# A change to a kernel

A Trainium2 kernel in raw Bass. Each change is traced through the code before it is run; then its result is given, and at the end why.

## The inputs

From the reference program:

~~~python
D_MODEL = 1024
BATCH = 1
SEQ = 256
DEPTH = 2
CHUNK = 64
N_LEFT_CHUNKS = 8
BAND = (N_LEFT_CHUNKS + 1) * CHUNK
HEAD_DIM = 64
N_HEADS_A = 8
N_HEADS_B = 8
A_W = N_HEADS_A * HEAD_DIM
B_W = N_HEADS_B * HEAD_DIM
MIX_W = A_W + B_W
REL_CLIP = 256
Q_BLOCK = 128
LRU_WIDTH = D_MODEL
LRU_BLOCKS = 4
LRU_BLOCK_W = LRU_WIDTH // LRU_BLOCKS
CONV_WIDTH = 4
LRU_C = 8.0
D_FF = -(-(8 * D_MODEL) // (3 * 256)) * 256
RMS_EPS = 1e-6
N_ATTN_LAYERS = (DEPTH + 1) // 2
N_REC_LAYERS = DEPTH // 2
N_ATTN_HEADS = D_MODEL // HEAD_DIM
N_DIFF_HEADS = N_ATTN_HEADS // 4
DIL_GROUPS = ((128, 1), (512, 4), (2048, 16))
HEADS_PER_DIL = (N_ATTN_HEADS - N_DIFF_HEADS) // len(DIL_GROUPS)
N_DIL_HEADS = HEADS_PER_DIL * len(DIL_GROUPS)
DIL_WIDTH = N_DIL_HEADS * HEAD_DIM
DIFF_QK_DIM = HEAD_DIM // 2
DIFF_QK_WIDTH = N_DIFF_HEADS * 2 * DIFF_QK_DIM
DIFF_V_WIDTH = N_DIFF_HEADS * HEAD_DIM
ATTN_IN_WIDTH = 3 * DIL_WIDTH + 2 * DIFF_QK_WIDTH + DIFF_V_WIDTH
BLOCK = 128
HGRN_HEADS = 8
def setup_inputs(seed=0):
    out = dict(first_inputs(seed))
    for name, value in second_inputs(seed + 1).items():
        if name != "x":
            out[name + "_2"] = value
    return out
def setup_inputs(seed=0):
    import zlib
    import numpy as np
    out = dict(_drawn_inputs(seed))
    spreads = {}
    factors = {'rg_b_a': 8.0,
     'rg_b_i': 8.0,
     'attn_norm_2': 7.052,
     'dil_q_gain_2': 8.0,
     'dil_k_gain_2': 8.0,
     'diff_q_gain_2': 4.808,
     'diff_k_gain_2': 5.316,
     'diff_lambda_q2_2': 5.207,
     'diff_lambda_k2_2': 3.546,
     'diff_out_gain_2': 5.576,
     'ffn_norm_2': 3.454,
     'hgrn_norm_2': 4.36,
     'hgrn_lb_logits_2': 3.228,
     'hgrn_out_gain_2': 3.561,
     'moe_norm_2': 3.072}
    for name, (base, spread) in spreads.items():
        noise = np.random.default_rng([zlib.crc32(name.encode()), seed]).standard_normal(out[name].shape)
        drawn = base * np.exp(spread * noise) if base else spread * noise
        out[name] = __import__('jax').numpy.asarray(drawn.astype(out[name].dtype))
    for name, factor in factors.items():
        out[name] = (out[name] * factor).astype(out[name].dtype)
    return out
~~~

## The kernel

This version passes the check below. Parts that the changes do not touch are left out, as marked.

~~~python
from contextlib import ExitStack
import concourse.bass as bass
from concourse import mybir
P = 128
D = 1024
SEQ = 256
KT = D // P
TT = SEQ // P
HD = 64
KEYS = P + SEQ
N_HEADS_A = 8
N_HEADS_B = 8
CHUNK = 64
REL_CLIP = 256
D_FF = 2816
CHUNKS_FF = (D_FF + 511) // 512
# ... lines 17 to 25 left out
NE = 8
# ... lines 27 to 31 left out
MASKED = 1e30
NS = 7
# ... lines 34 to 41 left out
AX = mybir.AxisListType
def build(nc, a, out):
    ctx = ExitStack()
    with ctx:
        def sb(name, shape, dt=F32):
            return ctx.enter_context(nc.sbuf_tensor(name, shape, dt))
        def sem(name):
            return ctx.enter_context(nc.semaphore(name))
# ... lines 50 to 57 left out
        ps = ctx.enter_context(nc.psum_tensor("ps", [P, 8, 512], F32))
# ... lines 59 to 66 left out
        XN = page(2).rearrange("p (t d) -> p t d", t=TT)
        HT = page(1).rearrange("p (k t) -> p k t", k=KT)
# ... lines 69 to 72 left out
        gpre = sb("gpre", [P, D])
# ... lines 74 to 76 left out
        ident = sb("ident", [P, P])
        ones128 = sb("ones128", [P, P])
        ones64 = sb("ones64", [P, P])
        ones32 = sb("ones32", [P, P])
        before = sb("before", [P, P])
# ... lines 82 to 84 left out
        dist = sb("dist", [P, 4, KEYS])
# ... lines 86 to 89 left out
        epscol = sb("epscol", [P, 2])
        sumsq = sb("sumsq", [P, 32])
        rstd = sb("rstd", [P, 32])
        neg_max = sb("neg_max", [P, 2, 16])
# ... lines 94 to 96 left out
        wrouter = sb("wrouter", [P, KT, NE])
# ... lines 98 to 131 left out
        landed = [sem(f"landed{s}") for s in range(NS)]
        x_in = [sem(f"x_in{t}") for t in range(TT)]
        rows_in = sem("rows_in")
# ... lines 135 to 140 stand in the diff
        ident_ok = sem("ident_ok")
        dist_ok = sem("dist_ok")
        mask_ok = sem("mask_ok")
        bias_ok = sem("bias_ok")
# ... lines 145 to 159 left out
        s_evac = sem("s_evac")
# ... lines 161 to 233 left out
        E_plan = project(E_w_in, several("F", 2304, 2) + several("H", 2816, 1) + several("F", 0, 6) + several("H", 1536, 3))
# ... lines 235 to 240 left out
        class Steps:
            def __init__(self, eng, s):
                self.eng, self.s, self.n = eng, s, 0
            def link(self, ins):
                self.n += 1
                ins.then_inc(self.s, 1)
                self.eng.wait_ge(self.s, self.n)
# ... lines 248 to 269 left out
        norm_gains = [("norm_mix_pre", 0), ("norm_ffn_pre", 0), ("norm_mix_pre", 1), ("norm_ffn_pre", 1),
# ... lines 271 to 284 left out
        def norm_sums(act, k, t):
            if k:
                act.wait_ge(s_x, 2 * (k - 1) + t + 1)
            else:
                act.wait_ge(x_in[t], 16)
            nc.scalar.activation(unread[:, t, :], X[:, t, :], ACT.Square, scale=float(D) ** -0.5,
                                 accum_out=sumsq[:, 2 * k + t:2 * k + t + 1]).then_inc(s_ss, 1)
# ... lines 292 to 301 left out
        def norm_gpsimd(pool, step, k, t):
            if 1 <= k <= 4:
                m = k - 1
                c = 16 + 4 * m + 2 * t
                pool.wait_ge(s_yss, 4 * m + 2 * t + 2)
                step.link(nc.gpsimd.tensor_scalar(sumsq[:, c:c + 1], sumsq[:, c:c + 1], sumsq[:, c + 1:c + 2], EPS, ALU.add, ALU.add))
                nc.gpsimd.tensor_tensor(rstd[:, 16 + 2 * m + t:17 + 2 * m + t], sumsq[:, c:c + 1], halves[:, 0:1],
                                        ALU.pow).then_inc(s_yrstd, 1)
            c = 2 * k + t
            pool.wait_ge(s_ss, c + 1)
            step.link(nc.gpsimd.tensor_scalar(sumsq[:, c:c + 1], sumsq[:, c:c + 1], EPS, None, ALU.add))
            nc.gpsimd.tensor_tensor(rstd[:, c:c + 1], sumsq[:, c:c + 1], halves[:, 0:1], ALU.pow).then_inc(s_rstd, 1)
        has_post = lambda k: 1 <= k <= 4
        def post_gain(dve, k, t):
# ... lines 316 to 318 left out
            for h in (1, 0):
# ... lines 320 to 322 left out
                nc.vector.tensor_tensor(XN[:, t, d], Y[:, t, d], gpost[:, d], ALU.mult).then_inc(s_yg, 1)
        def residual(dve, k, t):
            m = k - 1
            if has_post(k):
# ... lines 327 to 329 left out
                nc.vector.scalar_tensor_tensor(X[:, t, :], XN[:, t, :], rstd[:, c:c + 1], X[:, t, :],
                                               ALU.mult, ALU.add).then_inc(s_x, 1)
            else:
                dve.wait_ge(*y_done(m, t))
# ... lines 334 to 340 stand in the diff
                nc.vector.scalar_tensor_tensor(XN[:, t, d], X[:, t, d], rstd[:, c:c + 1], gpre[:, d],
                                               ALU.mult, ALU.mult).then_inc(s_xn, 1)
        def norm_low(dve, k, t):
# ... lines 344 to 346 left out
                return
            for h in range(2):
# ... lines 349 to 354 stand in the diff
                for kt in range(4):
                    mm = nc.tensor.transpose(ps[:, 4 + 2 * t + h, kt * P:(kt + 1) * P],
                                             XN[:, t, (4 * h + kt) * P:(4 * h + kt + 1) * P], ident[:, :])
# ... lines 358 to 405 left out
        def by_columns(pe, u, bank, fs=(0, 1), ts=(0, 1)):
# ... lines 407 to 423 left out
        def by_tokens(pe, u, bank, ts=(0, 1)):
# ... lines 425 to 454 left out
        def unit_tensor(pe, plan, j, banks, part=None):
# ... lines 456 to 462 left out
            bank = ps[:, banks[j], :]
# ... lines 464 to 497 left out
        def ffn_tensor(pe, n):
# ... lines 499 to 527 left out
            def turn(c, t, bank):
                pe.wait_ge(s_v, count_ff(n, c, t))
                for f in range(width_ff(c) // P):
                    mm = nc.tensor.transpose(ps[:, bank + t, f * P:(f + 1) * P], whole[:, t, f * P:(f + 1) * P], ident[:, :])
                mm.then_inc(s_ft, 1)
# ... lines 533 to 589 left out
        def ffn_scalar(act, n):
# ... lines 591 to 597 left out
            def high(c, t):
# ... lines 599 to 602 left out
                bank = ps[:, (0 if c == CHUNKS_FF - 1 else 2) + t, 0:w]
# ... lines 604 to 618 left out
        def ffn_vector(dve, n):
# ... lines 620 to 627 left out
            def low(c, t):
                dve.wait_ge(s_hh, count_ff(n, c, t))
                w = width_ff(c)
                bank = ps[:, (0 if c == CHUNKS_FF - 1 else 2) + t, 0:w]
# ... lines 632 to 653 left out
        def setup_gpsimd(pool, step):
            nc.gpsimd.iota(disti[:, 0:P], [[-1, P]], base=0, channel_multiplier=1)
            nc.gpsimd.iota(disti[:, P:], [[-1, SEQ]], base=P, channel_multiplier=1)
            nc.gpsimd.iota(distm[:, :], [[1, 3 * CAP]], base=0, channel_multiplier=0)
            nc.gpsimd.memset(ones128[:, :], 1.0)
            nc.gpsimd.memset(stickmask[:, :], 0.0)
            nc.gpsimd.memset(causal[:, :, :], 1.0)
            nc.gpsimd.memset(restart[:, :], 1.0)
            step.link(nc.gpsimd.memset(scores_T[:, :, :, :], 0.0))
            nc.gpsimd.tensor_copy(iota_j[:, :], distm[:, :]).then_inc(const_ok, 1)
            pool.wait_ge(const_ok, 1)
            for q in range(2):
                step.link(nc.gpsimd.affine_select(out=causal[64 * q:64 * q + 64], in_=causal[64 * q:64 * q + 64],
                                                  compare_op=ALU.is_ge, fill=0.0, base=0, pattern=[[0, 2], [1, CHUNK]],
                                                  channel_multiplier=-1))
            nc.gpsimd.memset(restart[:, :].rearrange("p (c t) -> p c t", t=CHUNK)[:, :, 0:1], 0.0)
            nc.gpsimd.affine_select(out=before[:, :], in_=ones128[:, :], compare_op=ALU.is_gt, fill=0.0, base=0,
                                    pattern=[[1, P]], channel_multiplier=-1)
            keys_select(stickmask, ALU.is_gt, 0, 1, -MASKED).then_inc(mask_ok, 1)
# ... lines 673 to 727 left out
        def params_last(dve, step):
# ... lines 729 to 736 left out
            nc.vector.tensor_scalar(neg_lam, neg_lam, -LAM_INIT, None, ALU.add).then_inc(params_ok, 1)
# ... lines 738 to 741 left out
        def setup_ln(act):
            act.wait_ge(exp_par, 2)
            nc.scalar.activation(e24, e24, ACT.Ln, bias=1.0).then_inc(exp_par, 1)
        QK = page(3, 2).rearrange("p (f t) -> p f t", t=SEQ)
# ... lines 746 to 750 left out
        A_bias = page(8, 2)[:, 0:8 * KEYS].rearrange("p (h k) -> p h k", h=8)
# ... lines 752 to 755 left out
        A_banks = (0, 1, 2, 3) + (0, 1) * 4
        A_head = lambda n: n + 8 if n < 8 else n - 8
# ... lines 758 to 763 stand in the diff
            def scores(m):
                pair_ = (2 * m, 2 * m + 1)
                pe.wait_ge(s_evac, (2, 2, 4, 4, 8, 8, 10, 10)[m])
# ... lines 767 to 777 left out
            def turn(m):
                for n in (2 * m, 2 * m + 1):
                    if n < 8:
                        pe.wait_ge(a_w, n // 4 + 1)
                    else:
                        pe.wait_ge(a_pn, n // 4 - 1)
                    if n >= 2:
                        pe.wait_ge(a_pt, n - 1)
                    if n == 8:
                        pe.wait_ge(s_evac, 12)
                    for c in range(3):
                        mm = nc.tensor.transpose(ps[:, A_turn_bank(n), c * P:(c + 1) * P],
                                                 A_sc[n // 4][:, n % 4, c * P:(c + 1) * P], ident[:, :])
                    mm.then_inc(a_t, 1)
            def values(m):
                pe.wait_ge(a_pt, 2 * m + 2)
                if m >= 2:
                    pe.wait_ge(a_ot, m - 1)
                if m == 4:
                    pe.wait_ge(s_evac, 12)
                for t in range(TT):
                    for n in (2 * m, 2 * m + 1):
                        g = A_head(n)
                        o = ps[HD * (n % 2):HD * (n % 2) + HD, 2 + m % 2, :]
                        mm = nc.tensor.matmul(o[:, t * P:SEQ], V[:, t, g * HD:(g + 1) * HD],
                                              A_pt[:, n % 2, t * SEQ:SEQ + t * P], start=(t == 0), stop=(t == 1))
                        if t:
                            mm.then_inc(a_pv, 1)
# ... lines 806 to 843 left out
        def A_scalar(act, step):
# ... lines 845 to 867 left out
            def exps(b):
                act.wait_ge(a_mx, b - 1)
                c0 = 4 * (b - 2)
                for i in range(4):
                    for t, c in enumerate((slice(0, P), slice(P, KEYS))):
                        ins = nc.scalar.activation(A_sc[b][:, i, c], A_sc[b][:, i, c], ACT.Exp,
                                                   bias=neg_max[:, t, c0 + i:c0 + i + 1],
                                                   accum_out=sums[:, t, c0 + i:c0 + i + 1])
                ins.then_inc(a_e, 1)
            def turned(n):
# ... lines 878 to 880 left out
                nc.scalar.activation(A_pt[:, n % 2, :], ps[:, A_turn_bank(n), 0:KEYS], ACT.Copy).then_inc(a_pt, 1)
# ... lines 882 to 906 left out
                turned(2 * m), turned(2 * m + 1)
            highs_to(act, A_out[3][0] + 1)
# ... lines 909 to 916 stand in the diff
                for n in ns:
                    dve.wait_ge(a_s, n + 1)
                    nc.vector.tensor_tensor(A_sc[n // 4][:, n % 4, :], ps[:, 4 + n % 2, 0:KEYS], stickmask[:, :],
                                            ALU.add).then_inc(a_sc, 1)
            def biased(*ns):
                for n in ns:
# ... lines 923 to 926 left out
                    nc.vector.tensor_tensor(sc[:, n % 4, P:KEYS], ps[:, 4 + n % 2, P:KEYS], A_bias[:, g, P:KEYS][:, ::-1],
                                            ALU.add).then_inc(a_sc, 1)
# ... lines 929 to 933 left out
            def softplus(b):
                dve.wait_ge(a_ln, b + 1)
                nc.vector.scalar_tensor_tensor(A_na, A_sc[b], 0.0, A_na, ALU.max, ALU.add).then_inc(a_sp, 1)
# ... lines 937 to 943 left out
            def log_weights(b):
                dve.wait_ge(a_cum, b + 1)
                nc.vector.tensor_tensor(A_sc[b], A_sc[b], A_na, ALU.subtract).then_inc(a_d, 1)
            def maxima(b):
# ... lines 948 to 950 left out
                nc.vector.tensor_reduce(neg_max[:, 1, c], A_sc[b][:, :, P:KEYS], AX.X, ALU.max, negate=True).then_inc(a_mx, 1)
# ... lines 952 to 967 left out
            stick_sums(0)
            stick_scores(6)
# ... lines 970 to 975 stand in the diff
            biased(9)
            stick_sums(1)
# ... lines 978 to 1042 left out
        def R_scalar(act, step):
            norm_scalar(act, 2)
            for j in range(4):
                act.wait_ge(*used(R_plan[j][1]))
                for f in range(2):
                    ins = nc.scalar.activation(R_xc[:, 2 * j + f, :], ps[:, j, f * SEQ:(f + 1) * SEQ], ACT.Identity,
                                               bias=column("conv_b", 2 * j + f),
                                               scale=column("conv_w", TAPS * KT + 2 * j + f))
                ins.then_inc(r_x, 1)
            for h in range(2):
                for j in range(4 * h, 4 * h + 4):
                    act.wait_ge(*gates_done(j))
                    bank = ps[:, 4 + j % 4, :]
# ... lines 1056 to 1070 left out
        def R_vector(dve, step):
            norm_vector(dve, 2)
            for u in range(4):
                dve.wait_ge(r_x, u + 1)
                for k in (2, 1, 0):
                    late = TAPS - k
                    for f in range(2):
                        v = R_xc[:, 2 * u + f, late:]
                        ins = nc.vector.scalar_tensor_tensor(v, ps[:, u, f * SEQ:(f + 1) * SEQ - late],
# ... lines 1080 to 1101 left out
            for n in range(4):
                dve.wait_ge(r_h, n + 1)
                dve.wait_ge(s_evac, R_plan[4 + n][2] + 1)
# ... lines 1105 to 1107 left out
        E_sc = [page(i)[:, c:c + 3 * KEYS].rearrange("p (n k) -> p n k", n=3) for i, c in ((7, 0), (8, 0), (2, 0), (9, 2 * KEYS))]
        E_pt = page(9)[:, 0:2 * KEYS].rearrange("p (n k) -> p n k", n=2)
        E_sq = page(10).rearrange("p (n k) -> p n k", k=512)
        E_rs = page(11).rearrange("p (n k) -> p n k", k=512)
        e_sq, e_nn, e_rt, e_inv, e_qn, e_s, e_sc, e_mx, e_e, e_r, e_pn, e_t, e_pt, e_pv, e_ot = (
            sem("e_" + n) for n in ("sq", "nn", "rt", "inv", "qn", "s", "sc", "mx", "e", "r", "pn", "t", "pt", "pv", "ot"))
        E_banks = (0, 1, 2, 3) + (0, 1) * 4
        heads_of = lambda x: [12 + x] if x < 4 else [x - 4, x, x + 4]
# ... lines 1116 to 1127 stand in the diff
            first_tokens(pe, 4, first_units(E_plan, 4))
            pe.wait_ge(const_ok, 2)
            def half(j, part):
# ... lines 1131 to 1141 stand in the diff
                for n in range(2):
                    m = 2 * x + n
                    if m >= 2:
                        pe.wait_ge(e_sc, m - 1)
# ... lines 1146 to 1150 left out
                    nc.tensor.matmul(ps[:, E_score_bank(m), P:KEYS], QK[r, fq, P:SEQ], QK[r, fk, :], start=True, stop=True,
                                     tile_position=(r0, 0)).then_inc(e_s, 1)
            def pair_scores(p):
                x, n = pair_of(p)
# ... lines 1155 to 1167 stand in the diff
            def turned_weights(c, weights):
                if c >= 2:
                    pe.wait_ge(e_pt, c - 1)
                for b in range(3):
                    mm = nc.tensor.transpose(ps[:, 6 + c % 2, b * P:(b + 1) * P], weights[:, b * P:(b + 1) * P], ident[:, :])
                mm.then_inc(e_t, 1)
            def turn(x):
                pe.wait_ge(e_pn, x + 1)
                turned_weights(x, E_sc[x][:, 0, :])
            def pair_turn(p):
                x, n = pair_of(p)
                pe.wait_ge(e_pn, x + 2)
                for i in range(2):
                    turned_weights(pair_head(p) + i, E_sc[x % 4 + i][:, n, :])
            def values(x):
                head = 12 + x
# ... lines 1184 to 1189 stand in the diff
                nc.tensor.matmul(o[:, P:SEQ], V[:, 1, head * HD:(head + 1) * HD], E_pt[:, x % 2, SEQ:KEYS],
                                 start=False, stop=True).then_inc(e_pv, 1)
            def pair_values(p):
                x, n = pair_of(p)
                head = heads_of(x)[n]
# ... lines 1195 to 1201 stand in the diff
                    for i in range(2):
                        v = V[:, t, (head + i) * HD:(head + i + 1) * HD]
                        mm = nc.tensor.matmul(ps[HD * i:HD * i + HD, 2 + p % 2, t * P:SEQ], v, E_pt[:, i, t * SEQ:SEQ + t * P],
                                              start=(t == 0), stop=(t == 1))
                        if t:
                            mm.then_inc(e_pv, 1)
# ... lines 1208 to 1211 left out
            half(6, 0), scores(0)
            half(6, 1), scores(1), sum_squares(4)
            half(7, 0), turn(0)
            half(7, 1), values(0), scores(2), sum_squares(5)
            half(8, 0), turn(1)
# ... lines 1217 to 1237 stand in the diff
        def E_scalar(act, step):
            norm_scalar(act, 4)
            def squares(i):
                if i < 8:
                    act.wait_ge(s_evac, E_plan[E_norm_unit[i]][2] + 1)
                else:
                    act.wait_ge(e_ot, 4)
                if i >= 4:
                    act.wait_ge(e_nn, i - 3)
                nc.scalar.activation(E_sq[:, i % 4, :], E_rows(i), ACT.Square).then_inc(e_sq, 1)
            def evac(j):
# ... lines 1249 to 1252 left out
                else:
                    c0 = 768 if j == 2 else 256 * (j - 9)
                    unit_scalar(act, E_plan, j, E_banks, V[:, :, c0:c0 + 256])
            def root(i):
# ... lines 1257 to 1263 stand in the diff
                sc = E_sc[x % 4]
                for t, c in enumerate(tile_cols):
# ... lines 1266 to 1270 left out
            def turned(c):
# ... lines 1272 to 1274 left out
                nc.scalar.activation(E_pt[:, c % 2, :], ps[:, 6 + c % 2, 0:KEYS], ACT.Copy).then_inc(e_pt, 1)
            def output(x):
                head = 12 + x
                r = slice(HD * (head % 2), HD * (head % 2) + HD)
                act.wait_ge(e_pv, x + 1)
                nc.scalar.activation(OT[r, head // 2, :], ps[r, 3, 0:SEQ], ACT.Copy).then_inc(e_ot, 1)
            def pair_output(p):
                x, n = pair_of(p)
                act.wait_ge(e_pv, pair_head(p) + 2)
                nc.scalar.activation(OT[:, heads_of(x)[n] // 2, :], ps[:, 2 + p % 2, 0:SEQ], ACT.Copy).then_inc(e_ot, 1)
# ... lines 1285 to 1310 left out
            evac(10)
            output(3)
# ... lines 1313 to 1326 stand in the diff
            dve.wait_ge(const_ok, 2)
            def normalise(i):
                dve.wait_ge(e_rt, i + 1)
                nc.vector.reciprocal(E_rs[:, i % 4, :], E_rs[:, i % 4, :]).then_inc(e_inv, 1)
                dve.wait_ge(e_inv, i + 1)
                nc.vector.scalar_tensor_tensor(E_rows(i), E_rows(i), E_gain[i], E_rs[:, i % 4, :], ALU.mult,
                                               ALU.mult).then_inc(e_qn, 1)
            def biased(x):
                sc = E_sc[x]
                for n in range(2):
                    m = 2 * x + n
                    dve.wait_ge(e_s, m + 1)
                    nc.vector.scalar_tensor_tensor(sc[:, n, :], dist[:, 3, :], -slope_of(12 + x), ps[:, E_score_bank(m), 0:KEYS],
                                                   ALU.mult, ALU.add).then_inc(e_sc, 1)
                dve.wait_ge(e_sc, 2 * x + 2)
                k = 2 * x
# ... lines 1343 to 1362 stand in the diff
                k = 2 * x
                if x < 4:
                    step.link(nc.vector.reciprocal(sums[:, :, k:k + 2], sums[:, :, k:k + 2]))
                    step.link(nc.vector.tensor_scalar(sums[:, :, k + 1:k + 2], sums[:, :, k + 1:k + 2], neg_lam, None, ALU.mult))
                    for t, c in enumerate(tile_cols):
                        ins = nc.vector.tensor_scalar(sc[:, 0, c], sc[:, 0, c], sums[:, t, k:k + 1], None, ALU.mult)
                    step.link(ins)
                    for t, c in enumerate(tile_cols):
                        ins = nc.vector.scalar_tensor_tensor(sc[:, 0, c], sc[:, 1, c], sums[:, t, k + 1:k + 2], sc[:, 0, c],
# ... lines 1372 to 1385 left out
            normalise(5)
            normalised(2)
            biased(3)
# ... lines 1389 to 1401 stand in the diff
        G_ls, G_mx, G_ad = (page(i).rearrange("p (u n) -> p u n", u=4) for i in (9, 10, 11))
        G_sq = page(5).rearrange("p (u n) -> p u n", u=4)
# ... lines 1404 to 1419 left out
        def G_tensor(pe):
            first_tokens(pe, 6, first_units(G_plan, 4))
            def half(j, part=None):
                unit_tensor(pe, G_plan, j, G_banks, part)
# ... lines 1424 to 1440 left out
            def states(h):
                pe.wait_ge(g_ks, h + 1)
                if h % 2 == 0:
                    pe.wait_ge(s_evac, G_evac(8 + h // 2))
# ... lines 1445 to 1464 left out
            def sum_squares(u):
                pe.wait_ge(g_sq, u + 1)
                if u == 0:
                    pe.wait_ge(g_at, HG)
                    pe.wait_ge(g_ks, HG)
                    pe.wait_ge(g_st, HG)
                nc.tensor.matmul(ps[:, G_norm_bank[u], :], ones128[:, :], G_sq[:, u, :], start=True, stop=True).then_inc(g_nn, 1)
# ... lines 1472 to 1489 left out
        def G_scalar(act, step):
# ... lines 1491 to 1501 left out
            for u in range(4):
                act.wait_ge(g_kk, u + 1)
                nc.scalar.activation(G_ad[:, u, :], G_ad[:, u, :], ACT.Exp).then_inc(g_ex2, 1)
                for f in (2 * u, 2 * u + 1):
                    nc.scalar.activation(G_k[:, f, :], G_ls[:, u, (f % 2) * SEQ:(f % 2 + 1) * SEQ], ACT.Exp,
                                         bias=ln_1lb[:, f:f + 1])
# ... lines 1508 to 1528 left out
            def keys(h):
# ... lines 1530 to 1567 left out
        def G_vector(dve, step):
# ... lines 1569 to 1606 left out
            def products(h):
# ... lines 1608 to 1613 left out
                for n, (x, y) in enumerate(((G_q, 0), (G_k, 1), (G_q, 3), (G_k, 2))):
                    ins = nc.vector.tensor_tensor(pr[:, n], x[:, h, :], e[:, y], ALU.mult)
# ... lines 1616 to 1627 left out
            def states(h):
# ... lines 1629 to 1633 left out
                nc.vector.scalar_tensor_tensor(st[:, 2], st[:, 1], G_dec[:, h, 2:3], ps[:, 6, 2 * P:3 * P],
                                               ALU.mult, ALU.add).then_inc(g_st, 1)
# ... lines 1636 to 1650 left out
            for u in range(4):
# ... lines 1652 to 1655 left out
                dve.wait_ge(s_evac, G_evac(12 + u))
                nc.vector.tensor_tensor(o, o, pair(G_g, u), ALU.mult).then_inc(g_y, 1)
        LOGIT, OH0, OH1, MASK, GATE, POS, TMP, CUM = (rt[:, n, :].rearrange("p (t e) -> p t e", t=TT) for n in range(8))
# ... lines 1659 to 1662 left out
        XNl = page_r(2).rearrange("p (t d) -> p t d", t=TT)
        XNh = page_r(7).rearrange("p (t d) -> p t d", t=TT)
# ... lines 1665 to 1667 left out
        M_y = page_r(5).rearrange("p (v d) -> p v d", v=2)
        M_sel = page_r(6)[:, 0:TT * CAP].rearrange("p (t j) -> p t j", t=TT)
        M_selT = page_r(6)[:, 256:256 + SEQ]
# ... lines 1671 to 1676 stand in the diff
        m_sel, m_ga, m_xh, m_xl, m_tr, m_st, m_sct, m_sc, m_yh, m_yl = (
            sem("m_" + n) for n in ("sel", "ga", "xh", "xl", "tr", "st", "sct", "sc", "yh", "yl"))
# ... lines 1679 to 1702 left out
        def split_high(act, i, k):
            act.wait_ge(landed[slot_of(k)], 16 * M_per_slot * i + (M_n0[slot_of(k)] + 16 * (k // NS + 1)))
            nc.scalar.activation(unit_parts(k)[0], ring[:, slot_of(k), 0:2048], ACT.Copy).then_inc(m_hi, 1)
        def split_low(dve, i, k):
            dve.wait_ge(m_hi, NU * i + (k + 1))
            high, low = unit_parts(k)
            nc.vector.tensor_tensor(low, ring[:, slot_of(k), 0:2048], high, ALU.subtract).then_inc(m_lo, 1)
# ... lines 1710 to 1713 left out
        def gather(pe, g):
            half, src = g // 2, (XNh, XNl)[g % 2]
# ... lines 1716 to 1721 left out
        def scatter(r, bank):
            for v in range(2):
                mm = nc.tensor.matmul(ps[:, bank, :], M_selT[:, r // 2 * P:(r // 2 + 1) * P],
                                      M_y[:, v, r % 2 * 512:(r % 2 + 1) * 512], start=(v == 0), stop=(v == 1))
            mm.then_inc(m_sct, 1)
        def M_tensor(pe):
# ... lines 1728 to 1739 stand in the diff
            nc.tensor.matmul(ps[:, 5, NE:2 * NE], before[:, :], MASK[:, 1, :], start=False, stop=True)
# ... lines 1741 to 1746 stand in the diff
            pe.wait_ge(m_sel, 1)
            gather(pe, 0)
# ... lines 1749 to 1752 left out
            def turn(i, c):
                pe.wait_ge(m_h, 4 * i + (c // 2 + 1))
                if c:
                    pe.wait_ge(m_ht, 7 * i + c)
                for f in range(4):
                    mm = nc.tensor.transpose(ps[:, 4, f * CAP:(f + 1) * CAP], M_h[:, c % 2, f * P:(f + 1) * P], ident[:, :])
                mm.then_inc(m_tt, 1)
# ... lines 1760 to 1772 left out
            def down_unit(i, k):
                kind, p, q = M_units[k]
                c, half = 2 * p + q // 2, q % 2
# ... lines 1776 to 1786 left out
            with pe.Fori(0, n * NE) as i:
                pe.wait_ge(m_xh, 2 * i + 2)
                pe.wait_ge(m_xl, 2 * i + 2)
                for k in range(NU):
                    if M_units[k][0] == DOWN_U:
                        down_unit(i, k)
                    else:
# ... lines 1794 to 1799 stand in the diff
                            pe.wait_ge(m_yl, i + 1)
                        scatter(r, 7)
                    if k in TURN_AT:
                        turn(i, TURN_AT[k])
# ... lines 1804 to 1815 left out
            pe.wait_ge(m_yl, n * NE + 1)
            pe.wait_ge(m_xl, n * (2 * NE) + 2)
            for r, bank in enumerate((7, 0, 1, 2)):
# ... lines 1819 to 1831 stand in the diff
            n = act.value_load(nblk[0:1, 0:1], min_val=1, max_val=2)
            def tokens_high(half, fills):
                act.wait_ge(m_ga, fills)
                nc.scalar.activation(XTE[:, 0, 4 * half:4 * half + 4].rearrange("p k j -> p (k j)"),
                                     ps[:, GATHER_BANK[2 * half], :], ACT.Copy).then_inc(m_xh, 1)
# ... lines 1837 to 1848 left out
            with act.Fori(0, n * NE) as i:
                for k in range(NU):
# ... lines 1851 to 1859 left out
                    if k == SELT_AT:
                        act.wait_ge(m_tr, i + 1)
                        nc.scalar.activation(M_selT, ps[:, 7, 0:SEQ], ACT.Copy).then_inc(m_st, 1)
# ... lines 1863 to 1867 left out
                nc.scalar.activation(M_y[:, 0, :].rearrange("p (h n) -> p h n", h=2), ps[:, 5:7, :], ACT.Copy).then_inc(m_yh, 1)
        def M_vector(dve, step):
# ... lines 1870 to 1884 stand in the diff
                if k == 1:
                    nc.vector.tensor_tensor(M_w[:, 1], M_top[:, 1], M_top[:, 0], ALU.subtract).then_inc(m_top, 1)
                step.link(nc.vector.tensor_tensor(onehot, src, M_top[:, k].to_broadcast([P, TT, NE]), ALU.is_equal))
                for t in range(TT):
                    ins = nc.vector.tensor_tensor_scan(CUM[:, t, :], onehot[:, t, :], onehot[:, t, :], 0.0, ALU.add, ALU.bypass)
                step.link(ins)
                step.link(nc.vector.scalar_tensor_tensor(onehot, CUM, 1.0, onehot, ALU.is_equal, ALU.mult))
                if k == 0:
# ... lines 1893 to 1901 stand in the diff
            nc.vector.scalar_tensor_tensor(POS, ps[:, 5, 0:2 * NE].rearrange("p (t e) -> p t e", t=TT), 1.0, MASK,
                                           ALU.add, ALU.mult).then_inc(m_route, 1)
            dve.wait_ge(m_route, 1)
            step.link(nc.vector.tensor_scalar(POS, POS, -1.0, None, ALU.add))
# ... lines 1906 to 1912 left out
            def tokens_low(half, fills):
                dve.wait_ge(m_ga, fills)
                nc.vector.tensor_copy(XTE[:, 1, 4 * half:4 * half + 4].rearrange("p k j -> p (k j)"),
                                      ps[:, GATHER_BANK[2 * half + 1], :]).then_inc(m_xl, 1)
# ... lines 1917 to 1927 left out
            def scattered(r, bank, e, done):
                x = X[:, r // 2, r % 2 * 512:(r % 2 + 1) * 512]
                nc.vector.scalar_tensor_tensor(x, ps[:, bank, :], GATE[:, r // 2, bass.ds(e, 1)], x,
                                               ALU.mult, ALU.add).then_inc(done, 1)
            def result(done):
                nc.vector.tensor_tensor(M_y[:, 1, :].rearrange("p (h n) -> p h n", h=2), ps[:, 5:7, :],
                                        M_y[:, 0, :].rearrange("p (h n) -> p h n", h=2), ALU.subtract).then_inc(done, 1)
            select(0, 0)
            dve.wait_ge(m_ex, 1)
            step.link(nc.vector.tensor_scalar(M_w[:, 0], M_w[:, 1], 1.0, None, ALU.add))
            step.link(nc.vector.reciprocal(M_w[:, 0], M_w[:, 0]))
            step.link(nc.vector.tensor_tensor(M_w[:, 1], M_w[:, 1], M_w[:, 0], ALU.mult))
            for k, onehot in enumerate((OH0, OH1)):
# ... lines 1941 to 1950 stand in the diff
            with dve.Fori(0, n * NE) as i:
                for k in range(NU):
                    if k + AHEAD < NU:
                        split_low(dve, i, k + AHEAD)
# ... lines 1955 to 1974 left out
            for r, bank in enumerate((7, 0, 1, 2)):
                dve.wait_ge(m_sct, n * (4 * NE) + (r + 1))
                x = X[:, r // 2, r % 2 * 512:(r % 2 + 1) * 512]
                nc.vector.scalar_tensor_tensor(x, ps[:, bank, :], GATE[:, r // 2, NE - 1:NE], x,
                                               ALU.mult, ALU.add).then_inc(m_out, 1)
        @block.sync
        def _(sp):
            x_rows = a["x"][0].rearrange("(t p) d -> p t d", p=P)
            sp.dma_start(X[:, 0, :], x_rows[:, 0, :]).then_inc(x_in[0], 16)
            for u, (shape, src) in enumerate(weights):
# ... lines 1985 to 1988 left out
                sp.dma_start(shape(slot_raw(u)), src).then_inc(landed[u % NS_EARLY], 16)
            def expert_load(e, k):
# ... lines 1991 to 2002 left out
                sp.dma_start(dst, src).then_inc(landed[slot_of(k)], 16)
# ... lines 2004 to 2031 left out
        def _(pool):
            step = Steps(pool, pool_step)
# ... lines 2034 to 2046 stand in the diff
                if 1 < k <= 4:
                    pool.wait_ge(s_x, 2 * (k - 1))
                    pool.dma_start(gpost[:, :], row_of(*post_gains[k - 1])).then_inc(gpost_in, 16)
                norm_gpsimd(pool, step, k, 0)
# ... lines 2051 to 2059 stand in the diff
            F_scalar(act, 1)
            E_scalar(act, step)
            F_scalar(act, 2)
# ... lines 2063 to 2065 left out
        def _(dve):
# ... lines 2067 to 2077 left out
        def _(pe):
# ... lines 2079 to 2100 left out
~~~

## The check

Each version is built for the chip and then run in the instruction-level simulator with its race detector on. The run must end, and the outputs must be finite and agree with the reference within bounds. A version can fail by a data race, a semaphore race, a deadlock, NaN or inf, wrong values, a read of memory that it has not written, or a refusal by the build. The simulator fills memory that was never written with NaN and refuses most reads of bytes that still belong to an earlier tile.

## Change 1, to the kernel above

~~~diff
--- before.py
+++ after.py
@@ -135,6 +135,7 @@
         small_in = sem("small_in")
         side_in = sem("side_in")
         gpre_in = sem("gpre_in")
+        gpre_first_in = sem("gpre_first_in")
         gpost_in = sem("gpost_in")
         s_out = sem("s_out")
         const_ok = sem("const_ok")
@@ -334,7 +335,10 @@
                 nc.vector.tensor_tensor(X[:, t, :], X[:, t, :], Y[:, t, :], ALU.add).then_inc(s_x, 1)
         def normalise_tokens(dve, k, t):
             c = 2 * k + t
-            dve.wait_ge(gpre_in, 16 * (k + 1))
+            if k:
+                dve.wait_ge(gpre_in, 16 * k)
+            else:
+                dve.wait_ge(gpre_first_in, 16)
             dve.wait_ge(s_rstd, c + 1)
             for h in range(2):
                 d = slice(512 * h, 512 * h + 512)
@@ -349,6 +353,9 @@
                 dve.wait_ge(s_hth, 4 * k + 2 * t + h + 1)
                 nc.vector.tensor_tensor(HTl[:, t, 4 * h:4 * h + 4, :].rearrange("p k n -> p (k n)"), ps[:, 4 + 2 * t + h, :],
                                         HTh[:, t, 4 * h:4 * h + 4, :].rearrange("p k n -> p (k n)"), ALU.subtract).then_inc(s_htl, 1)
+        def keep_busy(n, bank):
+            for _ in range(n):
+                nc.tensor.matmul(ps[:, bank, 0:P], ident[:, :], ident[:, :], start=True, stop=True)
         def norm_turn(pe, k, t):
             for h in range(2):
                 pe.wait_ge(s_xn, 4 * k + 2 * t + h + 1)
@@ -758,6 +765,7 @@
         A_turn_bank = lambda n: 6 + n % 2 if n < 8 else n % 2
         def A_tensor(pe):
             pe.wait_ge(ident_ok, 1)
+            keep_busy(18, 7)
             norm_turn(pe, 0, 0)
             def half(j, part):
                 unit_tensor(pe, A_plan, j, A_banks, part)
@@ -909,8 +917,6 @@
             output(7)
         def A_vector(dve, step):
             norm_vector(dve, 0)
-            dve.wait_ge(side_in, 16)
-            nc.vector.memset(A_bias[0:CHUNK, :, P:P + CHUNK], -MASKED).then_inc(bias_ok, 1)
             columns_vector(dve, step)
             params_first(dve, step)
             def stick_scores(*ns):
@@ -970,6 +976,8 @@
             log_weights(0)
             stick_scores(7)
             minus_abs(1)
+            dve.wait_ge(side_in, 16)
+            nc.vector.memset(A_bias[0:CHUNK, :, P:P + CHUNK], -MASKED).then_inc(bias_ok, 1)
             dve.wait_ge(bias_ok, 1)
             biased(8)
             softplus(1)
@@ -1116,12 +1124,14 @@
         pair_map = lambda p: 8 + 2 * p
         pair_head = lambda p: 4 + 2 * p
         pair_of = lambda p: (4 + 2 * (p // 3), p % 3)
+        pair_banks = lambda p: (2, 3) if p == 1 else (4, 5)
         E_gain = [gains[:, 1:2], column("diff_k_gain")] + [gains[:, 0:1]] * 3 + [column("dil_k_gain")] * 3 + [gains[:, 2:3]]
         E_row = (12, 14, 0, 2, 4, 6, 8, 10)
         E_norm_unit = (0, 1, 3, 4, 5, 6, 7, 8)
         slope_of = lambda head: 2.0 ** (-8.0 * (head + 1) / (N_DIL + N_DIFF))
         tile_cols = (slice(0, P), slice(P, KEYS))
-        E_score_bank = lambda m: 4 + m % 2 if m < 14 else m % 2
+        mean_bank = lambda i: 2 if i < 8 else E_banks[10]
+        E_score_bank = lambda m: 4 + m % 2
         def E_rows(i):
             return (QK[:, E_row[i]:E_row[i] + 2, :] if i < 8 else OT[:, 6:8, :]).rearrange("p f t -> p (f t)")
         def E_tensor(pe):
@@ -1131,11 +1141,13 @@
                 unit_tensor(pe, E_plan, j, E_banks, part)
             def sum_squares(i):
                 pe.wait_ge(e_sq, i + 1)
-                if i:
+                if i == 8:
+                    pe.wait_ge(s_evac, E_plan[10][2] + 1)
+                elif i:
                     pe.wait_ge(e_rt, i)
                 else:
                     pe.wait_ge(s_evac, E_plan[2][2] + 1)
-                nc.tensor.matmul(ps[:, 2, :], (ones32 if i < 2 else ones64)[:, :], E_sq[:, i % 4, :],
+                nc.tensor.matmul(ps[:, mean_bank(i), :], (ones32 if i < 2 else ones64)[:, :], E_sq[:, i % 4, :],
                                  start=True, stop=True).then_inc(e_nn, 1)
             def scores(x):
                 pe.wait_ge(e_qn, 2)
@@ -1155,13 +1167,15 @@
                 m = pair_map(p)
                 f = heads_of(x)[n] // 2
                 pe.wait_ge(e_qn, 8)
-                if p == 3:
-                    pe.wait_ge(s_evac, E_plan[11][2] + 1)
-                pe.wait_ge(e_sc, m)
+                if p == 1:
+                    pe.wait_ge(e_rt, 8)
+                    pe.wait_ge(e_ot, 3)
+                else:
+                    pe.wait_ge(e_sc, m if p != 2 else m - 2)
                 for c, q, keys in ((slice(0, P), slice(0, P), slice(0, P)), (slice(P, KEYS), slice(P, SEQ), slice(0, SEQ))):
                     for i in range(2):
                         r = slice(HD * i, HD * i + HD)
-                        mm = nc.tensor.matmul(ps[:, E_score_bank(m + i), c], QK[r, f, q], QK[r, 6 + f, keys], start=True,
+                        mm = nc.tensor.matmul(ps[:, pair_banks(p)[i], c], QK[r, f, q], QK[r, 6 + f, keys], start=True,
                                               stop=True, tile_position=(HD * i, 0))
                         if c.start:
                             mm.then_inc(e_s, 1)
@@ -1184,6 +1198,8 @@
                 pe.wait_ge(e_pt, x + 1)
                 if x:
                     pe.wait_ge(e_ot, x)
+                if x == 3:
+                    pe.wait_ge(e_sc, 12)
                 o = ps[HD * (head % 2):HD * (head % 2) + HD, 3, :]
                 nc.tensor.matmul(o[:, 0:SEQ], V[:, 0, head * HD:(head + 1) * HD], E_pt[:, x % 2, 0:SEQ],
                                  start=True, stop=False)
@@ -1195,7 +1211,6 @@
                 pe.wait_ge(e_pt, pair_head(p) + 2)
                 if p == 0:
                     pe.wait_ge(s_evac, E_plan[11][2] + 1)
-                    pe.wait_ge(e_rt, 9)
                 else:
                     pe.wait_ge(e_ot, 3 + p)
                 for t in range(TT):
@@ -1217,21 +1232,20 @@
             half(8, 1), values(1), scores(3), sum_squares(6)
             half(9, 0), turn(2), sum_squares(7)
             half(9, 1), values(2)
-            half(10, 0), turn(3), pair_scores(0)
-            half(10, 1), pair_scores(1), values(3)
-            half(11, 0), pair_scores(2), sum_squares(8)
-            half(11, 1)
-            for p in range(3):
+            half(10, 0), turn(3), pair_scores(0), pair_scores(1)
+            half(10, 1), pair_scores(2), values(3)
+            half(11, 0), pair_scores(3), sum_squares(8)
+            half(11, 1), pair_scores(4)
+            pair_turn(0)
+            pair_scores(5)
+            pair_values(0)
+            for p in range(1, 6):
                 pair_turn(p)
-                pair_scores(3 + p)
                 pair_values(p)
             pe.wait_ge(e_qn, 9)
-            pe.wait_ge(e_sc, 14)
+            pe.wait_ge(e_sc, 20)
+            pe.wait_ge(e_ot, 10)
             out_tensor(pe, E_out, 2, OT, 0, 0)
-            for p in range(3, 6):
-                pair_turn(p)
-                pair_values(p)
-            pe.wait_ge(e_ot, 10)
             for n in range(1, 4):
                 out_tensor(pe, E_out, 2, OT, n, 0)
             out_last_tokens(pe, E_out, 2, OT)
@@ -1257,7 +1271,7 @@
                 act.wait_ge(e_nn, i + 1)
                 if i >= 4:
                     act.wait_ge(e_qn, i - 3)
-                nc.scalar.activation(E_rs[:, i % 4, :], ps[:, 2, :], ACT.Sqrt, bias=epscol[:, 0:1],
+                nc.scalar.activation(E_rs[:, i % 4, :], ps[:, mean_bank(i), :], ACT.Sqrt, bias=epscol[:, 0:1],
                                      scale=1.0 / (HD // 2 if i < 2 else HD)).then_inc(e_rt, 1)
             def exps(x):
                 act.wait_ge(e_mx, x + 1)
@@ -1313,14 +1327,15 @@
             squares(8)
             exps(4)
             exps(5)
-            root(8)
             evac(11)
             for p in range(6):
-                if p == 3:
+                if p == 2:
                     exps(6)
                     exps(7)
                 turned(pair_head(p)), turned(pair_head(p) + 1)
                 pair_output(p)
+                if p == 3:
+                    root(8)
             highs_to(act, E_out[3][0] + 1)
         def E_vector(dve, step):
             norm_vector(dve, 4)
@@ -1343,20 +1358,19 @@
                 for t, c in enumerate(tile_cols):
                     ins = nc.vector.tensor_reduce(neg_max[:, t, k:k + 2], sc[:, 0:2, c], AX.X, ALU.max, negate=True)
                 ins.then_inc(e_mx, 1)
-            def pair_biased(x):
+            def pair_biased(p):
+                x, n = pair_of(p)
                 dve.wait_ge(e_t, x - 2)
-                for n in range(3):
-                    for i in range(2):
-                        head, m = heads_of(x + i)[n], 8 + 6 * (x // 2 - 2) + 2 * n + i
-                        dve.wait_ge(e_s, m + 1)
-                        nc.vector.scalar_tensor_tensor(E_sc[x % 4 + i][:, n, :], dist[:, head // 4, :], -slope_of(head),
-                                                       ps[:, E_score_bank(m), 0:KEYS], ALU.mult, ALU.add).then_inc(e_sc, 1)
-                dve.wait_ge(e_sc, 14 + 6 * (x // 2 - 2))
                 for i in range(2):
-                    k = 2 * (x + i)
-                    for t, c in enumerate(tile_cols):
-                        ins = nc.vector.tensor_reduce(neg_max[:, t, k:k + 1], E_sc[x % 4 + i][:, :, c], AX.XY, ALU.max, negate=True)
-                    ins.then_inc(e_mx, 1)
+                    head, m = heads_of(x + i)[n], pair_map(p) + i
+                    dve.wait_ge(e_s, m + 1)
+                    nc.vector.scalar_tensor_tensor(E_sc[x % 4 + i][:, n, :], dist[:, head // 4, :], -slope_of(head),
+                                                   ps[:, pair_banks(p)[i], 0:KEYS], ALU.mult, ALU.add).then_inc(e_sc, 1)
+            def greatest(x):
+                dve.wait_ge(e_sc, 14 if x < 6 else 20)
+                for t, c in enumerate(tile_cols):
+                    ins = nc.vector.tensor_reduce(neg_max[:, t, 2 * x:2 * x + 1], E_sc[x % 4][:, :, c], AX.XY, ALU.max, negate=True)
+                ins.then_inc(e_mx, 1)
             def normalised(x):
                 sc = E_sc[x % 4]
                 dve.wait_ge(e_e, x + 1)
@@ -1389,13 +1403,20 @@
             normalise(6)
             normalised(3)
             normalise(7)
-            pair_biased(4)
+            for p in range(3):
+                pair_biased(p)
+            greatest(4)
+            greatest(5)
+            pair_biased(3)
             normalised(4)
             normalised(5)
-            normalise(8)
-            pair_biased(6)
+            pair_biased(4)
+            pair_biased(5)
+            greatest(6)
+            greatest(7)
             normalised(6)
             normalised(7)
+            normalise(8)
             lows_to(dve, E_out[3][0] + 1)
         G_q, G_k, G_b, G_g, G_o = (tiles(i) for i in (3, 4, 5, 7, 3))
         G_v = page(6).rearrange("p (t d) -> p t d", t=TT)
@@ -1671,6 +1692,7 @@
         ident_r = page_r(6)[:, 512:512 + P]
         m_lg, m_top, m_ex, m_mask, m_pos, m_route, m_out = (
             sem("m_" + n) for n in ("lg", "top", "ex", "mask", "pos", "route", "out"))
+        m_zero = sem("m_zero")
         m_ht32, m_nh, m_nl = (sem("m_" + n) for n in ("ht32", "nh", "nl"))
         m_hi, m_lo, m_used = (sem("m_" + n) for n in ("hi", "lo", "used"))
         m_sg, m_h, m_tt, m_hh, m_ht = (sem("m_" + n) for n in ("sg", "h", "tt", "hh", "ht"))
@@ -1728,12 +1750,16 @@
             pe.wait_ge(small_in, 16 * 5)
             for t in range(TT):
                 if t:
+                    keep_busy(12, 2)
                     norm_turn(pe, 7, 1)
+                    keep_busy(3, 2)
                 pe.wait_ge(m_ht32, 2 * t + 2)
                 for kt in range(KT):
-                    mm = nc.tensor.matmul(ps[:, 0, t * NE:(t + 1) * NE], HT[:, kt, t * P:(t + 1) * P], wrouter[:, kt, :],
-                                          start=(kt == 0), stop=(kt == KT - 1))
+                    mm = nc.tensor.matmul(ps[:, 0, t * 6 * NE:(t + 1) * 6 * NE].rearrange("p (r e) -> p r e", e=NE),
+                                          HT[:, kt, t * P:(t + 1) * P],
+                                          wrouter[:, kt:kt + 1, :].to_broadcast([P, 6, NE]), start=(kt == 0), stop=(kt == KT - 1))
             mm.then_inc(m_lg, 1)
+            keep_busy(8, 2)
             pe.wait_ge(m_mask, 1)
             nc.tensor.matmul(ps[:, 5, 0:NE], before[:, :], MASK[:, 0, :], start=True, stop=True)
             nc.tensor.matmul(ps[:, 5, NE:2 * NE], ones128[:, :], MASK[:, 0, :], start=True, stop=False)
@@ -1741,6 +1767,7 @@
             for t in range(TT):
                 mm = nc.tensor.matmul(ps[:, 5, 2 * NE:3 * NE], ones128[:, :], MASK[:, t, :], start=(t == 0), stop=(t == TT - 1))
             mm.then_inc(m_pos, 1)
+            keep_busy(8, 2)
             pe.wait_ge(m_route, 1)
             n = pe.value_load(nblk[0:1, 0:1], min_val=1, max_val=2)
             pe.wait_ge(m_nl, 2)
@@ -1794,6 +1821,8 @@
                         columns_unit(i, k)
                     if k in SCATTER_AT:
                         r = SCATTER_AT[k]
+                        if r == 0:
+                            pe.wait_ge(m_zero, 1)
                         if r:
                             pe.wait_ge(m_sc, 4 * i + r)
                         else:
@@ -1819,13 +1848,11 @@
                 scatter(r, bank)
         def M_scalar(act, step):
             split_high(act, 0, 0)
-            norm_sums(act, 7, 0)
-            split_high(act, 0, 1)
-            norm_sums(act, 7, 1)
-            split_high(act, 0, 2)
             for t in range(TT):
+                norm_sums(act, 7, t)
                 act.wait_ge(s_xn, 4 * 7 + 2 * t + 2)
                 nc.scalar.activation(XNh[:, t, :], XN[:, t, :], ACT.Copy).then_inc(m_nh, 1)
+                split_high(act, 0, 1 + t)
             act.wait_ge(m_top, 1)
             nc.scalar.activation(M_w[:, 1], M_w[:, 1], ACT.Exp).then_inc(m_ex, 1)
             act.wait_ge(m_route, 1)
@@ -1870,15 +1897,15 @@
             split_low(dve, 0, 0)
             for t in range(TT):
                 residual(dve, 7, t)
-                if t:
-                    split_low(dve, 0, 1)
                 normalise_tokens(dve, 7, t)
                 for h in range(2):
                     dve.wait_ge(s_tr, 4 * 7 + 2 * t + h + 1)
                     nc.vector.tensor_copy(HT[:, 4 * h:4 * h + 4, t * P:(t + 1) * P],
                                           ps[:, 4 + 2 * t + h, :].rearrange("p (k t) -> p k t", k=4)).then_inc(m_ht32, 1)
+                dve.wait_ge(m_nh, t + 1)
+                nc.vector.tensor_tensor(XNl[:, t, :], XN[:, t, :], XNh[:, t, :], ALU.subtract).then_inc(m_nl, 1)
             dve.wait_ge(m_lg, 1)
-            step.link(nc.vector.tensor_copy(LOGIT, ps[:, 0, 0:TT * NE].rearrange("p (t e) -> p t e", t=TT)))
+            step.link(nc.vector.tensor_copy(LOGIT, ps[:, 0, 0:TT * 6 * NE].rearrange("p (t r) -> p t r", t=TT)[:, :, 0:NE]))
             src = LOGIT
             for k, onehot in enumerate((OH0, OH1)):
                 step.link(nc.vector.tensor_reduce(M_top[:, k], src, AX.X, ALU.max))
@@ -1893,9 +1920,6 @@
                     step.link(nc.vector.scalar_tensor_tensor(TMP, OH0, -MASKED, LOGIT, ALU.mult, ALU.add))
                     src = TMP
             nc.vector.tensor_tensor(MASK, OH0, OH1, ALU.add).then_inc(m_mask, 1)
-            for t in range(TT):
-                dve.wait_ge(m_nh, t + 1)
-                nc.vector.tensor_tensor(XNl[:, t, :], XN[:, t, :], XNh[:, t, :], ALU.subtract).then_inc(m_nl, 1)
             dve.wait_ge(m_pos, 1)
             step.link(nc.vector.tensor_reduce(M_cnt[0:1, 0:1], ps[0:1, 5, 2 * NE:3 * NE], AX.X, ALU.max))
             step.link(nc.vector.tensor_scalar(nblk[0:1, 0:1], M_cnt[0:1, 0:1], float(CAP), 1.0, ALU.is_gt, ALU.add))
@@ -1941,10 +1965,9 @@
                 ins = nc.vector.tensor_tensor(onehot, onehot, M_w[:, k].to_broadcast([P, TT, NE]), ALU.mult)
             step.link(ins)
             step.link(nc.vector.tensor_tensor(GATE, OH0, OH1, ALU.add))
-            nc.vector.tensor_copy(ident_r, ident[:, :])
-            nc.vector.memset(M_selT.bitcast(F32), 0.0)
-            step.link(nc.vector.memset(M_y.bitcast(F32), 0.0))
+            step.link(nc.vector.tensor_copy(ident_r, ident[:, :]))
             nc.vector.memset(M_cnt[:, 1:2], 0.0).then_inc(m_yl, 1)
+            split_low(dve, 0, 1)
             tokens_low(0, 2)
             tokens_low(1, 4)
             split_low(dve, 0, 2)
@@ -2034,13 +2057,13 @@
             bias = a["attn_rel_bias"]
             setup_gpsimd_first(pool, step)
             row_of = lambda name, i: a[name][i].partition_broadcast(P)
-            pool.dma_start(gpre[:, :], row_of(*norm_gains[0])).then_inc(gpre_in, 16)
+            norm_gpsimd(pool, step, 0, 0)
+            norm_gpsimd(pool, step, 0, 1)
+            setup_gpsimd(pool, step)
+            pool.wait_ge(landed[2], 16)
             pool.dma_start(A_bias, bass.AP(tensor=bias.tensor, offset=1,
                                            ap=[[1, P], [2 * REL_CLIP + 1, N_HEADS_A], [1, KEYS]])).then_inc(side_in, 16)
             pool.dma_start(gpost[:, :], row_of(*post_gains[0])).then_inc(gpost_in, 16)
-            norm_gpsimd(pool, step, 0, 0)
-            norm_gpsimd(pool, step, 0, 1)
-            setup_gpsimd(pool, step)
             for k in range(1, 8):
                 pool.wait_ge(s_xn, 4 * k)
                 pool.dma_start(gpre[:, :], row_of(*norm_gains[k])).then_inc(gpre_in, 16)
@@ -2051,9 +2074,12 @@
                 norm_gpsimd(pool, step, k, 1)
                 if k == 2:
                     distances_gpsimd(pool, step)
+            step.link(nc.gpsimd.memset(M_selT.bitcast(F32), 0.0))
+            nc.gpsimd.memset(M_y.bitcast(F32), 0.0).then_inc(m_zero, 1)
         @block.scalar
         def _(act):
             step = Steps(act, act_step)
+            act.dma_start(gpre[:, :], a[norm_gains[0][0]][norm_gains[0][1]].partition_broadcast(P)).then_inc(gpre_first_in, 16)
             A_scalar(act, step)
             F_scalar(act, 0)
             R_scalar(act, step)
~~~

### Trace

1. Hunks in order.
- `gpre_first_in` is added; `normalise_tokens` waits `gpre_in` 16k, or the new semaphore at k=0.
- `keep_busy` writes `ps[:, bank, 0:P]`: bank 7 in A, bank 2 in M.
- The A_bias wait and memset move to just before `biased(8)`.
- E gets `pair_banks`, `mean_bank` and new waits, and PE, Act and DVE are reordered.
- `m_zero` is added. Router logits are repeated 6 times in bank 0. M_scalar and M_vector are reordered.
- The zeroing of M_selT and M_y moves to Pool.
- Pool's A_bias and gpost loads move behind `landed[2]`; the first gpre load goes on the Act queue.

2. gpre counts. The Pool loop runs k=1..7, each load adding 16 to `gpre_in`. For k=1 the wait is 16, for k=4 it is 64, for k=7 it is 112: exact. Pool's first load overwrites the Act-queue data only after `pool.wait_ge(s_xn, 4 * k)` with k=1, and those four increments come from DVE reads that followed `gpre_first_in` 16. The DMA is a plain same-dtype copy, which the Act queue may issue.

3. A_bias. Can DVE touch it before it lands? The memset still follows `dve.wait_ge(side_in, 16)`, and `bias_ok` and `biased(8)` follow that. The two stick-breaking steps now ahead of it use `stickmask`, A_sc and A_na. Pool's `landed[2]` wait of 16 is met by load u=2. A later load into the same slot can only raise the value further, and its slot guard is in left-out lines. The gpost load serves k=1 residuals, still behind `gpost_in`.

4. `keep_busy(18, 7)` follows `ident_ok`. Norm transposes later write bank 7 on the same PE queue, and matmuls complete in order, so the `s_tr` that those transposes raise also covers the `keep_busy` matmuls for a reader of that bank.

5. E banks. E_banks by j is 0,1,2,3,0,1,0,1,0,1,0,1. Pair 0 (m=8) writes 4,5 after e_sc 8. Pair 1 (m=10) writes 2,3. Bank 2 was last read by root(7), hence `e_rt` 8. Bank 3 was last read by output(2), hence `e_ot` 3. Pair 2 (m=12) waits e_sc 10, which is pair 0's two reads. Pairs 3, 4, 5 wait 14, 16, 18, each releasing 4,5 from the preceding pair. DVE reads `pair_banks(p)[i]`, the same map.

6. Does values(3) overwrite pair 1's scores in bank 3? `if x == 3: pe.wait_ge(e_sc, 12)` covers m=10 and 11. That same wait precedes pair_values(0) into bank 2. pair_values(1) into bank 3 waits e_ot 4, after output(3); pair_values(2) waits 5, after pair_output(0).

7. The dropped `e_rt` 9 in pair_values(0) protected bank 2 from root(8). The mean is now in `E_banks[10]` = 0. It is written after evacuation of unit 10, and nothing rewrites bank 0 before the out projection, which waits `e_qn` 9 and so follows root(8).

8. Deadlock in E. Act runs evac(10), output(3), squares(8), exps(4), exps(5), evac(11). output(3) needs values(3), which needs pair_biased(1), which needs pair_scores(1), issued before half(10,1). output(2) must precede output(3), and evac(10) stands directly before that, so output(2) comes before evac(10); turn(3) is already issued too, so `e_ot` 3 is reachable. exps(4) needs greatest(4), with e_sc 14, from pairs 0-2. squares(8) precedes sum_squares(8), and half(11,1) follows, so evac(11) is met. No cycle up to here.

9. Later trips. pair_turn(0) needs e_pn 6: normalised(4) and (5), after pair_biased(3), whose scores precede sum_squares(8) on PE. pair_scores(5) needs e_sc 18, so pair_biased(4), whose scores are already issued. Act at p=2 runs exps(6) on e_mx 7: greatest(6) needs e_sc 20, met by pair_scores(5), issued before pair_values(0). pair_turn(3) needs e_pn 8, available after exps(7). root(8) after pair_output(3) needs only e_nn 9. The DVE normalise(8) comes last, and PE waits for it after all pairs. The chain closes.

10. E_sc reuse. p=0..2 write E_sc[0], [1] after e_t 2; p=3..5 write E_sc[2], [3] after e_t 4, so turns 2 and 3 have read them. `greatest` reads all three n after e_sc 14 or 20.

11. Out projection: e_sc 20 frees 4,5; e_ot 10 (4 singles + 6 pairs) frees 2,3 and implies e_pt 12, freeing 6,7.

12. M, `keep_busy(12, 2)` at t=1. Could bank 2 still be under evacuation for G? PE has passed `m_ht32` 2. This follows DVE's norm of token 0, which follows Act's norm_sums(7,0). Both engines' G programs stand earlier in their strict FIFO queues, so G's reads precede. The later calls stand before the first gather.

13. Router: columns t*48..t*48+47, six copies of 8. The copy takes `[:, :, 0:NE]` at stride 48, giving [P,2,8]: the t=0 and t=1 logits. The t=1 `start` clears bits of a closed group only, and data stays. A zero-step moving operand in a free dimension is an ordinary access pattern.

14. M_scalar against M_vector. DVE t=0 waits m_nh 1; Act supplies it after s_xn 30 without needing residual(7,1). Then Act does split 1 and norm_sums(7,1) on s_x 14. XNl lies over XN in page 2; token 0 is overwritten only after s_tr showed both transposes done and m_nh showed Act's read done. split_low runs 0, 1, 2 still in order, so m_lo keeps its meaning.

15. Pool zeroing. Pool has passed s_ss 16, which follows residual(7,1) and thereby all of G, a former user of pages 5 and 6. M_selT is columns 256-511, clear of ident_r at 512. The first reader is scatter r=0, which waits `m_zero` 1. Does Act overwrite M_selT without a wait on m_zero? Its write follows `m_tr`, the transpose into bank 7. The scatter still needs the preceding expert's M_selT, so that transpose should follow the scatters, but the SELT_AT and SCATTER_AT tables are left out. Act's M_y write follows the last down unit. The `m_yl` first increment survives on the M_cnt memset, and ident_r now has its own link.

16. Weighing: no printed line yields a fault. The riskiest new access is pair 1's scores in banks 2 and 3, closed by `e_rt` 8, `e_ot` 3 and values(3)'s `e_sc` 12. Residual doubt lies in the unseen scatter table and ring guards. The forecast is that the version should pass.

Verdict before the run: it passes the check (chance of passing: 82 in 100).

### Result

The version passed the check. It also gave the right result on a Trainium2 chip.

## Why change 1 passed

A near version deadlocked:

~~~text
DeadlockException: Deadlock detected!
simulate(): machine quiescent with 36 timeline(s) still parked — deadlock:
  core 0 I-1027: parked on SemWait { wait: SyncWait { sync_type: semaphore, id: 127, ant_name: Some("s_ss"), wait_mode: sem_ge_imm, wait_value: Some(11), wait_reg: None }, receive_overhead_ns: 35 }
  core 0 I-1726: parked on SemWait { wait: SyncWait { sync_type: semaphore, id: 189, ant_name: Some("e_pv"), wait_mode: sem_ge_imm, wait_value: Some(6), wait_reg: None }, receive_overhead_ns: 8 }
[cut]
~~~

From that version to this one:

~~~diff
--- before.py
+++ after.py
@@ -1131,4 +1131,5 @@
         slope_of = lambda head: 2.0 ** (-8.0 * (head + 1) / (N_DIL + N_DIFF))
         tile_cols = (slice(0, P), slice(P, KEYS))
+        mean_bank = lambda i: 2 if i < 8 else E_banks[10]
         E_score_bank = lambda m: 4 + m % 2
         def E_rows(i):
@@ -1142,10 +1143,10 @@
                 pe.wait_ge(e_sq, i + 1)
                 if i == 8:
-                    pe.wait_ge(e_sc, 11)
-                if i:
+                    pe.wait_ge(s_evac, E_plan[10][2] + 1)
+                elif i:
                     pe.wait_ge(e_rt, i)
                 else:
                     pe.wait_ge(s_evac, E_plan[2][2] + 1)
-                nc.tensor.matmul(ps[:, 2, :], (ones32 if i < 2 else ones64)[:, :], E_sq[:, i % 4, :],
+                nc.tensor.matmul(ps[:, mean_bank(i), :], (ones32 if i < 2 else ones64)[:, :], E_sq[:, i % 4, :],
                                  start=True, stop=True).then_inc(e_nn, 1)
             def scores(x):
@@ -1211,5 +1212,4 @@
                 if p == 0:
                     pe.wait_ge(s_evac, E_plan[11][2] + 1)
-                    pe.wait_ge(e_rt, 9)
                 else:
                     pe.wait_ge(e_ot, 3 + p)
@@ -1272,5 +1272,5 @@
                 if i >= 4:
                     act.wait_ge(e_qn, i - 3)
-                nc.scalar.activation(E_rs[:, i % 4, :], ps[:, 2, :], ACT.Sqrt, bias=epscol[:, 0:1],
+                nc.scalar.activation(E_rs[:, i % 4, :], ps[:, mean_bank(i), :], ACT.Sqrt, bias=epscol[:, 0:1],
                                      scale=1.0 / (HD // 2 if i < 2 else HD)).then_inc(e_rt, 1)
             def exps(x):
~~~

The easiest place to break was the PE–Act loop around `root(8)`. Change 1 moves `root(8)` behind `pair_output(3)` on Act. In the near version the mean of `sum_squares(8)` stood in bank 2, so `pair_values(0)`, which writes bank 2, waited `e_rt` 9. Only `root(8)` gives that ninth increment. Act reaches it after `pair_output(0)`, which waits `e_pv` at `pair_head(0) + 2` = 6, and `pair_values(0)` gives increments 5 and 6. That is a cycle. The message shows `e_pv` parked at 6. The parked `s_ss` 11 is Pool's k=5, t=0 norm, downstream. PE's own park is cut, so its wait on `e_rt` 9 is read from the code.

The passing version sends the mean to `mean_bank(8)` = `E_banks[10]` = 0, waits for unit 10's evacuation, and drops `e_rt` 9. Bank 2 then needs nothing from `root(8)`. Unit 11 uses bank 1, and PE waits `e_qn` 9 before the out projection, so bank 0 is kept until `root(8)` has read it. The code decides this: an in-order queue must not wait for an increment that stands on another queue behind a result that it issues itself only after that wait. Removing the wait while keeping bank 2 would let `pair_values(0)` overwrite the mean (not run).

The trace in hindsight. The forecast was right. Step 7 decided it, with steps 8 and 9 closing the chain.

- Step 3, "The two stick-breaking steps now ahead": at least five printed calls precede, `stick_sums(0)`, `stick_scores(6)`, `log_weights(0)`, `stick_scores(7)`, `minus_abs(1)`, besides `columns_vector` and `params_first`.
- Step 9, "needs only e_nn 9": `root(8)` also waits `e_qn` 5, met long before.
- Step 11, "implies e_pt 12": it is 16, four singles plus twelve.

Step 8's place for `output(2)` rests on left-out lines; `pair_scores(1)` needs `e_ot` 3 before `half(10, 1)`, so it had to precede `evac(10)`. Step 15 rests on unprinted tables, and step 3 on the unseen ring. The simulator and chip passes settle these doubts for this build and input.

To carry over. When a consumer is moved later on one in-order queue, check every wait for its increment on the other queues against what that consumer now stands behind. If such a wait guarded a PSUM bank, drop it only once the data has a bank that nothing rewrites before the read.
